# A change to a kernel

A Trainium2 kernel in Tile for eight cores. Each change is traced through the code before it is run; then its result is given, and at the end why.

## The inputs

From the reference program:

~~~python
D_MODEL = 1024
BATCH = 1
SEQ = 2048
DEPTH = 1
GRID_W = 64
CTX_LEN = 256
N_FOURIER_GROUPS = 4
FOURIER_GROUP_DIM = 128
FOURIER_WIDTH = N_FOURIER_GROUPS * FOURIER_GROUP_DIM
NA_HEADS = 8
HEAD_DIM = 64
NA_WIDTH = NA_HEADS * HEAD_DIM
IN_WIDTH = FOURIER_WIDTH + 3 * NA_WIDTH
WIN_ROWS = 8
WIN_COLS = 16
N_BRANCHES = 2
D_FF = 4 * D_MODEL
ROPE_THETA = 10000.0
NORM_EPS = 1e-6
N_MOD = 6
kernel_name = "hybrid_fourier_natten_dit_block"
_drawn_inputs = setup_float32
def setup_float32(seed: int = 0) -> dict:
    key = jax.random.key(0)
    ks = jax.random.split(key, 20)
    nrm = lambda k, shape, s: jax.random.normal(k, shape, jnp.float32) * s
    return {
        "x": nrm(ks[0], (BATCH, SEQ, D_MODEL), 1.0),
        "c": nrm(ks[1], (BATCH, D_MODEL), 1.0),
        "ctx": nrm(ks[2], (BATCH, CTX_LEN, D_MODEL), 1.0),
        "c_ctx": nrm(ks[3], (D_MODEL,), 1.0),
        "w_ada": nrm(ks[4], (DEPTH, D_MODEL, N_MOD * D_MODEL), D_MODEL ** -0.5),
        "b_ada": nrm(ks[5], (DEPTH, N_MOD * D_MODEL), 0.02),
        "norm1_g": 1.0 + nrm(ks[6], (DEPTH, D_MODEL), 0.02),
        "norm2_g": 1.0 + nrm(ks[7], (DEPTH, D_MODEL), 0.02),
        "w_in": nrm(ks[8], (DEPTH, D_MODEL, IN_WIDTH), D_MODEL ** -0.5),
        "q_norm_g": 1.0 + nrm(ks[9], (DEPTH, HEAD_DIM), 0.02),
        "k_norm_g": 1.0 + nrm(ks[10], (DEPTH, HEAD_DIM), 0.02),
        "rpb": nrm(ks[11], (DEPTH, NA_HEADS, 2 * WIN_ROWS - 1, 2 * WIN_COLS - 1), 0.1),
        "w_branch_gate": nrm(ks[12], (DEPTH, D_MODEL, N_BRANCHES * D_MODEL), D_MODEL ** -0.5),
        "w_fourier_out": nrm(ks[13], (DEPTH, FOURIER_WIDTH, D_MODEL), FOURIER_WIDTH ** -0.5),
        "w_attn_out": nrm(ks[14], (DEPTH, NA_WIDTH, D_MODEL), NA_WIDTH ** -0.5),
        "w_out": nrm(ks[15], (DEPTH, D_MODEL, D_MODEL), D_MODEL ** -0.5),
        "w_mlp1": nrm(ks[16], (DEPTH, D_MODEL, D_FF), D_MODEL ** -0.5),
        "w_mlp2": nrm(ks[17], (DEPTH, D_FF, D_MODEL), D_FF ** -0.5),
    }
def setup_float32(seed=0):
    import zlib
    import numpy as np
    out = dict(_drawn_inputs(seed))
    spreads = {}
    factors = {'norm1_g': 8.0, 'norm2_g': 3.38, 'q_norm_g': 8.0, 'k_norm_g': 8.0, 'rpb': 8.0}
    for name, (base, spread) in spreads.items():
        noise = np.random.default_rng([zlib.crc32(name.encode()), seed]).standard_normal(out[name].shape)
        drawn = base * np.exp(spread * noise) if base else spread * noise
        out[name] = __import__('jax').numpy.asarray(drawn.astype(out[name].dtype))
    for name, factor in factors.items():
        out[name] = (out[name] * factor).astype(out[name].dtype)
    return out
def setup_inputs():
    return {k: jnp.asarray(v).astype(jnp.bfloat16) for k, v in setup_float32(0).items()}
~~~

## The kernel

This version passes the check below. Parts that the changes do not touch are left out, as marked.

~~~python
import numpy as np
import concourse.bass as bass
from concourse import mybir
BF = mybir.dt.bfloat16
F16 = mybir.dt.float16
F32 = mybir.dt.float32
ALU = mybir.AluOpType
AF = mybir.ActivationFunctionType
KB = 1024
GROUPS = [list(range(8))]
ENGINES = {getattr(mybir.EngineType, e) for e in ("PE", "SP", "Pool", "DVE", "Activation")}
def input_shard_spec():
    eight = ("core_a", "core_b", "hbm")
    return {
        "ctx": (None, eight, None),
        "rpb": (None, eight, None, None),
    }
def _tables():
    p = np.arange(128)
    ident = np.eye(128, dtype=np.float16)
    block = (p[:, None] // 16 == p[None, :] // 16).astype(np.float16)
    d = np.arange(128)[:, None]
# ... lines 23 to 31 left out
    colmask = np.where(col_ok, 0.0, -30000.0)
    rho = np.arange(9)
    row_ok = (rho[None] >= a[:, None]) & (rho[None] < a[:, None] + 8)
    inner = np.where(row_ok[:, :, None] & col_ok[:, None, :], 0.0, -30000.0).reshape(128, 576)
# ... lines 36 to 40 left out
    ang = 2 * np.pi * ((n[None, :, :, :, None] * k[:, None, None, None, :]) % 2048) / 2048
    cs_t = (np.stack([np.cos(ang), np.sin(ang)], 4) / 32.0).reshape(8, 128, 4096).astype(np.float16)
    i = p % 16
    freq = 10000.0 ** (-(2.0 * i) / 32.0)
    t = np.arange(256)
    rope = np.zeros((8, 128, 4, 256), np.float16)
    for r in range(8):
        ar = freq[:, None] * (16 * (t // 128) + 2 * r + t % 128 // 64)[None]
        ac = freq[:, None] * (t % 64)[None]
        rope[r, :, 0], rope[r, :, 1] = np.cos(ar), np.sin(ar)
        rope[r, :, 2], rope[r, :, 3] = np.cos(ac), np.sin(ac)
    flip = np.zeros((128, 128), np.float16)
    flip[p, a * 64 + 63 - c] = 1.0
    return consts, masks, cs_t, rope, flip
def kernel(tc, ins, outs):
# ... lines 56 to 60 left out
    t_rope = nc.inline_tensor(rope_np, name="t_rope")
    t_flip = nc.inline_tensor(flip_np, name="t_flip")
    w_in = ins["w_in"][0].rearrange("(k p) n -> p k n", p=128)
# ... lines 64 to 70 left out
    b_ada = ins["b_ada"]
    out = outs[0][0].rearrange("(t r p) n -> p r t n", r=8, t=2)
    with (
        tc.sbuf_pool(name="sb", bufs=1) as pool,
        tc.psum_pool(name="ps", bufs=1) as pp,
        tc.tile_pool(name="dr", bufs=1, space=bass.MemoryType.DRAM) as dpool,
        tc.manual_schedule(engines=ENGINES),
    ):
        cnt = [0]
        def S(name, shape, dt, off):
            cnt[0] += 1
            return pool.tile(shape, dt, name=f"{name}_{cnt[0]}", offset=int(off * KB))
        def mm(shape, dt=F32):
            return pp.tile(shape, dt, name="mm", tag="mm", bufs=3)
        def big(shape, dt=F32):
            return pp.tile(shape, dt, name="big", tag="big", bufs=2)
        def aux(shape, dt=F32):
            return pp.tile(shape, dt, name="aux", tag="aux", bufs=1)
        def after(inst, other, why):
            tc.add_manual_dep(
                inst.ins, other.ins.name,
                mybir.DependencyInfo(mybir.DependencyClass.Sync, mybir.DependencyReason.DATA), reason=why,
            )
        chain = []
        def load(dst, src, behind=None):
            d = nc.sync.dma_start(out=dst, in_=src)
            if behind is not None:
                after(d, behind, "the exchange goes first")
            elif len(chain) >= 2:
                after(d, chain[-2], "short DMA queue")
            chain.append(d)
            return d
        xt = S("xt", [128, 2, 1024], BF, 160)
        hxT = S("hxT", [128, 8, 288], F16, 164)
        qT = S("qT", [128, 8, 256], F16, 168.5)
        kT = S("kT", [128, 8, 288], F16, 172.5)
        vT = S("vT", [64, 8, 288], F16, 177)
        th = S("th", [128, 16, 256], F16, 181.5)
        cst = S("cst", [128, 512], F16, 189.5)
        ident, block, rtab, ones = (cst[:, 128 * i : 128 * i + 128] for i in range(4))
        msk = S("msk", [128, 640], F16, 190.5)
        colmask, inner = msk[:, 0:64], msk[:, 64:640]
# ... lines 113 to 120 left out
        gn = S("gn", [128, 64], F32, sm + 0.8125)
        gqk = S("gqk", [128, 16], F32, sm + 0.625)
        modA = S("modA", [128, 16], F32, sm + 0.6875)
        st = S("st", [128, 16], F32, sm + 0.75)
# ... lines 125 to 129 left out
        gn_r = S("gn_r", [64, 128], BF, sm + 1.5)
        gq_r = S("gq_r", [8, 16], BF, sm + 1.75)
# ... lines 132 to 134 left out
        pid = nc.sync.partition_id()
# ... lines 136 to 141 left out
        rps = S("rps", [15, 31], BF, 56.25)
        nc.scalar.dma_start(out=ct[:], in_=ins["ctx"][0])
        nc.scalar.dma_start(out=cst[:], in_=t_consts[:, :])
        nc.scalar.dma_start(out=gn_r[0:8], in_=ins["norm1_g"][0].rearrange("(r c) -> r c", r=8))
        nc.scalar.dma_start(out=gn_r[8:16], in_=ins["norm2_g"][0].rearrange("(r c) -> r c", r=8))
        nc.scalar.dma_start(out=gn_r[16:64], in_=b_ada[0].rearrange("(r c) -> r c", r=48))
        nc.scalar.dma_start(out=gq_r[0:4], in_=ins["q_norm_g"][0].rearrange("(j i) -> j i", j=4))
        nc.scalar.dma_start(out=gq_r[4:8], in_=ins["k_norm_g"][0].rearrange("(j i) -> j i", j=4))
        nc.scalar.dma_start(out=rps[:], in_=ins["rpb"][0, 0])
        nc.gpsimd.memset(qT[64:128], 0.0)
        nc.gpsimd.memset(kT[64:128], 0.0)
        win = {}
        for idx, g in enumerate((2, 1, 3, 0)):
            win[g] = S("win", [128, 8, 512], BF, 8 * idx)
        chain.append(nc.sync.dma_start(out=win[3][:, 0:4], in_=w_in[:, 0:4, 1536:2048]))
        nc.vector.memset(epsb[:, 0:1], 1e-6)
# ... lines 158 to 162 left out
        ) as cc:
# ... lines 164 to 181 left out
            first = cc.last_trigger
            cc.wait_inc(s_ad1, n, acquire=[ad1all[:]])
            load(win[3][:, 4:8], w_in[:, 4:8, 1536:2048], behind=first)
            rope = S("rope", [128, 4, 256], F16, 157)
            nc.sync.dma_start(out=rope[:], in_=t_rope[bass.ds(pid, 1)][0])
            load(win[2][:], w_in[:, :, 1024:1536])
            load(win[1][:], w_in[:, :, 512:1024])
            rpd = dpool.tile([15, 128], BF, name="rpd")
            nc.gpsimd.memset(rp[:], 0.0)
            nc.gpsimd.tensor_copy(rp[:, 48:79], rps[:])
            nc.sync.dma_start(out=rpd[:], in_=rp[:])
# ... lines 193 to 200 left out
            wg = [S("wg", [128, 8, 512], BF, off) for off in (64, 72, 80, 88)]
            load(wg[0][:], w_gate[:, :, 0:512])
            grep = S("grep", [8, 8, 16], BF, 61)
            nc.vector.tensor_copy(grep[:], gq_r[:].unsqueeze(1).to_broadcast([8, 8, 16]))
            pg = aux([128, 72])
            nc.tensor.matmul(pg[:, 0:64], lhsT=gn_r[:], rhs=ident[0:64, 0:64], start=True, stop=True)
            nc.tensor.matmul(
                pg[:, 64:72], lhsT=grep[:].rearrange("p a b -> p (a b)"), rhs=ident[0:8, 0:8], start=True, stop=True
            )
# ... lines 210 to 217 left out
            )
            nc.scalar.activation(out=sq[0:32], in_=ct[:], func=AF.Square, accum_out=st[0:32, 2:3])
            nc.vector.tensor_copy(gn[:], pg[:, 0:64])
            nc.vector.tensor_copy(gqk[:, 0:4], pg[:, 64:68])
            nc.vector.tensor_scalar(out=gqk[:, 4:8], in0=pg[:, 68:72], scalar1=8.0, scalar2=None, op0=ALU.mult)
            nc.vector.tensor_scalar(out=gqk[:, 8:16], in0=gqk[:, 0:8], scalar1=-1.0, scalar2=None, op0=ALU.mult)
# ... lines 224 to 233 left out
            px = [mm([128, 4, 256], F16) for _ in range(2)]
            pc = mm([128, 8, 32], F16)
            for t in range(2):
                for k in range(8):
# ... lines 238 to 240 left out
            for k in range(8):
                nc.tensor.transpose(pc[:, k], ch[:, 128 * k : 128 * k + 128], ident[0:32, 0:32])
            shf = ad1all[:, 0:4].rearrange("p r m c -> p (r m) c")
            scl = ad1all[:, 4:8].rearrange("p r m c -> p (r m) c")
# ... lines 245 to 270 left out
            pat = "R (S i) j c -> S (i j) R c"
            vr = S("vr", [128, 4, 288], F16, 150)
            pv4 = [big([128, 2, 512]) for _ in range(2)]
            for k in range(8):
                for j in range(4):
                    nc.tensor.matmul(
                        pv4[j // 2][:, j % 2, 0:288], lhsT=win[3][:, k].rearrange("p (q j) -> p j q", j=4)[:, j],
                        rhs=hxT[:, k], start=k == 0, stop=k == 7,
                    )
            for h in range(2):
                nc.scalar.copy(vr[:, 2 * h : 2 * h + 2], pv4[h][:, :, 0:288])
            wperm, tabs = {}, {}
            def permute(g, off):
                wperm[g] = S("wperm", [128, 8, 4, 8, 16], BF, off)
                for k in range(8):
                    nc.vector.tensor_copy(
                        wperm[g][:, k].rearrange("p j h i -> p h j i"),
                        win[g][:, k].rearrange("p (h j i) -> p h j i", h=8, j=4),
                    )
            def tables(w):
                T0 = S("T0", [128, 4, 256], F16, 48 + 4 * w)
                T1 = S("T1", [128, 4, 256], F16, 50 + 4 * w)
                for a in range(2):
                    for T, jj, src, neg in ((T0, 0, 0, 0), (T0, 1, 1, 1), (T1, 0, 1, 0), (T1, 1, 0, 0)):
                        j = 2 * a + jj
                        nc.gpsimd.tensor_scalar(
                            out=T[:, j], in0=rope[:, 2 * a + src],
                            scalar1=gqk[:, 8 * neg + 4 * w + j : 8 * neg + 4 * w + j + 1], scalar2=None, op0=ALU.mult,
                        )
                tabs[w] = (T0, T1)
            permute(2, 32)
            tables(1)
            n = cc.remote_dma_broadcast_einops(vT[:], vr[:], remote_sem=s_v, rearrange=pat)
            cc.wait_inc(s_v, n, acquire=[vT[:]])
            tables(0)
            permute(1, 40)
            def project(w, g):
                nt = 288 if w else 256
                raw = S("raw", [128, 4, nt], F16, 128 if w else 130.5)
                sqk = S("sqk", [128, 4, nt], BF, 133 if w else 135.5)
                wp = wperm[g][:].rearrange("p k j h i -> p k j (h i)")
                if w:
                    pk = [mm([128, nt]) for _ in range(3)] + [aux([128, nt])]
                    for k in range(8):
                        for j in range(4):
                            nc.tensor.matmul(
                                pk[j][:], lhsT=wp[:, k, j], rhs=hxT[:, k, 0:nt], start=k == 0, stop=k == 7
                            )
                for j in range(4):
                    if w:
                        ps = pk[j]
                    else:
                        ps = big([128, nt])
                        for k in range(8):
                            nc.tensor.matmul(ps[:], lhsT=wp[:, k, j], rhs=hxT[:, k, 0:nt], start=k == 0, stop=k == 7)
                    nc.scalar.copy(raw[:, j], ps[:])
                    nc.vector.tensor_tensor(out=sqk[:, j], in0=raw[:, j], in1=raw[:, j], op=ALU.mult)
                    if not w and j == 1:
                        rotate(1, *kp)
                return raw, sqk, nt
            def rotate(w, raw, sqk, nt):
                pss = aux([128, nt])
                for j in range(4):
                    nc.tensor.matmul(pss[:], lhsT=block, rhs=sqk[:, j], start=j == 0, stop=j == 3)
                lnv = S("lnv", [128, nt], F32, 138)
                rst = S("rst", [128, nt], F16, 139.25 if w else 140)
                nc.scalar.activation(out=lnv[:], in_=pss[:], func=AF.Ln, bias=epsb[:, 1:2])
                nc.scalar.activation(out=rst[:], in_=lnv[:], func=AF.Exp, scale=-0.5)
                T0, T1 = tabs[w]
                ro = S("ro", [128, 2, 2, nt], F16, 141 if w else 143.5)
                for hf, T in ((0, T0), (1, T1)):
                    m0 = S("m0", [128, 4, 256], F16, 146 + 2 * hf)
                    nc.vector.tensor_tensor(out=m0[:], in0=raw[:, :, 0:256], in1=T[:], op=ALU.mult)
                    mv = m0[:].rearrange("p (a b) t -> p a b t", b=2)
                    nc.vector.tensor_tensor(out=ro[:, :, hf, 0:256], in0=mv[:, :, 0], in1=mv[:, :, 1], op=ALU.add)
                if w:
                    for j in range(4):
                        nc.vector.tensor_scalar(
                            out=ro[:, j // 2, j % 2, 256:288], in0=raw[:, j, 256:288],
                            scalar1=gqk[:, 4 + j : 5 + j], scalar2=None, op0=ALU.mult,
                        )
                rv = ro[:].rearrange("p a b t -> p (a b) t")
                nc.vector.tensor_tensor(
                    out=rv, in0=rv, in1=rst[:].unsqueeze(1).to_broadcast([128, 4, nt]), op=ALU.mult
                )
                if w:
                    n = cc.remote_dma_broadcast_einops(kT[0:64], rv, remote_sem=s_k, rearrange=pat)
                    cc.wait_inc(s_k, n, acquire=[kT[0:64]])
                else:
                    n = cc.remote_dma_broadcast_einops(qT[0:64], rv, remote_sem=s_q, rearrange=pat)
                    cc.wait_inc(s_q, n, acquire=[qT[0:64]])
            fT = S("fT", [128, 4, 256], F16, 152.5)
            def four(g):
                ps = mm([128, 256])
                for k in range(8):
                    nc.tensor.matmul(
                        ps[:], lhsT=win[0][:, k, 128 * g : 128 * g + 128], rhs=hxT[:, k, 0:256],
                        start=k == 0, stop=k == 7,
                    )
                nc.scalar.copy(fT[:, g], ps[:])
            def gate(m):
                ps = mm([128, 256])
                for k in range(8):
                    nc.tensor.matmul(
                        ps[:], lhsT=wg[m // 4][:, k, 128 * (m % 4) : 128 * (m % 4) + 128], rhs=hxT[:, k, 0:256],
                        start=k == 0, stop=k == 7,
                    )
                nc.scalar.activation(out=th[:, m], in_=ps[:], func=AF.Tanh, scale=0.5)
            kp = project(1, 2)
            qp = project(0, 1)
            four(0)
            rotate(0, *qp)
# ... lines 383 to 395 left out
            n = cc.remote_dma_broadcast_einops(pall[:], pq[:], remote_sem=s_p, repeat="R p a f -> S p R a f")
            cc.wait_inc(s_p, n, acquire=[pall[:]])
            p_sent = cc.last_trigger
            load(wg[1][:], w_gate[:, :, 512:1024], behind=p_sent)
# ... lines 400 to 410 left out
            for h in range(2):
                load(wo[:, :, 512 * h : 512 * h + 512], w_out[:, :, 512 * h : 512 * h + 512])
            ptb = big([128, 2, 8, 64])
            for h in range(2):
                nc.tensor.matmul(
                    ptb[:, h, 0:7].rearrange("p a b -> p (a b)"), lhsT=flip[:],
                    rhs=tbf[:, 7 * h : 7 * h + 7].rearrange("p a b -> p (a b)"), start=True, stop=True,
                )
            tb = S("tb", [128, 14, 64], F16, 20)
            nc.scalar.copy(tb[:].rearrange("p (h a) b -> p h a b", h=2), ptb[:, :, 0:7])
            bE = {}
            for e, (t, i0) in enumerate(((0, 6), (1, 4), (14, 2), (15, 0))):
                bE[t] = S("bE", [128, 768], F16, 1.75 + 1.5 * e)
                nc.vector.memset(bE[t][:, 512:768], 0.0)
                nc.vector.tensor_tensor(
                    out=bE[t][:, 0:512].rearrange("p (a b) -> p a b", a=8), in0=tb[:, i0 : i0 + 8],
                    in1=colmask.unsqueeze(1).to_broadcast([128, 8, 64]), op=ALU.add,
                )
            bI = S("bI", [128, 832], F16, 0)
            nc.vector.memset(bI[:, 512:768], 0.0)
            for c0, c1, i0 in ((0, 512, 0), (512, 576, 768)):
                nc.vector.tensor_tensor(
                    out=bI[:, i0 : i0 + c1 - c0],
                    in0=tb[:, 2 + c0 // 64 : 2 + c1 // 64].rearrange("p a b -> p (a b)"), in1=inner[:, c0:c1],
                    op=ALU.add,
                )
            gate(0)
            gate(1)
# ... lines 439 to 443 left out
            def geom(t):
                edge = t in bE
                return edge, 768 if edge else 832, min(max(t - 2, 0), 12)
# ... lines 447 to 492 left out
            def flip_p(t):
                edge, nk, b0 = geom(t)
                pr = live[t]
                pt = mm([128, 7, 128], F16)
                nu = 6 if edge else 7
                for u in range(nu):
                    nc.tensor.transpose(pt[:, u], pr[:, 128 * u : 128 * u + 128], ident)
                pT = S("pT", [128, 7, 128], F16, 19.5 + 1.75 * (t % 2))
                nc.vector.tensor_copy(pT[:, 0:nu], pt[:, 0:nu])
                live[t] = pT
# ... lines 503 to 519 left out
            def seq(e):
                ps = mm([128, 512])
                for h, (c0, c1) in enumerate(((0, 260), (260, 512))):
                    for r in range(8):
                        nc.tensor.matmul(
                            ps[:, c0:c1], lhsT=csb[:, r, e, h], rhs=pall[:, r, e, c0:c1], start=r == 0, stop=r == 7
                        )
                nc.scalar.copy(eo[e][:], ps[:])
            def spread(t):
                ab = S("ab", [128, 512], F16, 34 + t)
                nc.vector.tensor_tensor(
                    out=ab[:], in0=eo[0][:], in1=eo[1][:], op=ALU.subtract if t else ALU.add
                )
                A = ab[:, 0:260].rearrange("p (g l) -> p g l", g=4)
                B = ab[:, 260:512].rearrange("p (g l) -> p g l", g=4)
                yf = S("yf", [128, 4, 128], F16, 36 + t)
                nc.vector.tensor_copy(yf[:, :, 0:65:64], A[:, :, 0:65:64])
                nc.vector.tensor_tensor(out=yf[:, :, 1:64], in0=A[:, :, 1:64], in1=B, op=ALU.subtract)
                full = yf[:]
                rev = bass.AP(full.tensor, full.offset + 127, [full.ap[0], [128, 4], [-1, 63]])
                nc.vector.tensor_tensor(out=rev, in0=A[:, :, 1:64], in1=B, op=ALU.add)
                return yf
            def flip_y(t, yf):
                pt = mm([128, 4, 128], F16)
                for g in range(4):
                    nc.tensor.transpose(pt[:, g], yf[:, g], ident)
                nc.scalar.copy(yfT[:, :, 128 * t : 128 * t + 128], pt[:])
            uf = S("uf", [128, 8, 256], F16, 40)
            def merge_f(m):
                ps = mm([128, 256])
                for k in range(4):
                    nc.tensor.matmul(
                        ps[:], lhsT=fo[:, k, 128 * m : 128 * m + 128], rhs=yfT[:, k], start=k == 0, stop=k == 3
                    )
                nc.vector.scalar_tensor_tensor(
                    out=uf[:, m], in0=th[:, m], scalar=1.0, in1=ps[:], op0=ALU.add, op1=ALU.mult
                )
            gb = S("gb", [128, 2, 1024], F32, 48)
            def gains(w):
                dg = S("dg", [128, 8, 128], F16, 44)
                col, f = ((0, 0.5), (3, 1.0))[w]
                for k in range(8):
                    nc.vector.tensor_scalar(
                        out=dg[:, k], in0=ident, scalar1=ad2all[:, col, k : k + 1], scalar2=f, op0=ALU.mult,
                        op1=ALU.mult,
                    )
                for h in range(2):
                    ps = mm([128, 512])
                    nc.tensor.matmul(
                        ps[:], lhsT=ones, rhs=dg[:, 4 * h : 4 * h + 4].rearrange("p a b -> p (a b)"),
                        start=True, stop=True,
                    )
                    nc.scalar.copy(gb[:, w, 512 * h : 512 * h + 512], ps[:])
            mod2 = S("mod2", [128, 8], F32, 61.5)
            def finish_ada():
                a2 = ad2all[:].rearrange("p m k -> p (m k)")
                nc.vector.tensor_tensor(out=a2, in0=a2, in1=gn[:, 32:64], op=ALU.add)
                nc.vector.scalar_tensor_tensor(
                    out=mod2[:], in0=ad2all[:, 2], scalar=1.0, in1=gn[:, 8:16], op0=ALU.add, op1=ALU.mult
                )
            def ada2():
                pa = mm([128, 8])
                for m in range(4):
# ... lines 583 to 591 left out
                )
                cc.wait_inc(s_ad2, n, acquire=[ad2all[:]])
            fill = {t: [lambda t=t: gate(t + 2)] for t in range(12)}
            fill[6].append(lambda: seq(0))
            fill[7].append(lambda: seq(1))
            yfs = {}
            fill[8].append(lambda: yfs.update({0: spread(0), 1: spread(1)}))
            fill[9].append(lambda: flip_y(0, yfs[0]))
            fill[10].append(lambda: flip_y(1, yfs[1]))
            fill[11].append(ada2)
            fill[12] = [lambda: merge_f(0)]
            fill[13] = [lambda: merge_f(1)]
            fill[14] = [lambda: merge_f(2), finish_ada]
            fill[15] = [lambda: merge_f(3), lambda: merge_f(4), lambda: gains(0)]
# ... lines 606 to 614 left out
            )
            cc.wait_inc(s_y, n, acquire=[yrecv[:]])
            y_sent = cc.last_trigger
            w1, w2 = [], {}
            for g in range(8):
                w1.append(S("w1", [128, 8, 512], BF, (64, 72, 96, 112, 120, 80, 104, 88)[g]))
                load(w1[g][:], w_1[:, :, 512 * g : 512 * g + 512], behind=y_sent if g == 4 else None)
            gate(14)
            gate(15)
            nc.scalar.preload_act_table_set("natural_log_exp_and_others")
            for m in range(5, 8):
                merge_f(m)
            gains(1)
            yaT = S("yaT", [128, 4, 256], F16, 38)
# ... lines 629 to 647 left out
        x2 = S("x2", [128, 2, 1024], F16, 172.5)
# ... lines 649 to 654 left out
        def hidden(m, t0, t1):
            nt = t1 - t0
            ps = mm([128, nt])
            for k in range(8):
                nc.tensor.matmul(
                    ps[:], lhsT=w1[m // 4][:, k, 128 * (m % 4) : 128 * (m % 4) + 128], rhs=h2T[:, k, t0:t1],
                    start=k == 0, stop=k == 7,
                )
            rl = S("rl", [128, 256], BF, 186.5 + 0.5 * (m % 2))
            nc.scalar.activation(out=rl[:, 0:nt], in_=ps[:], func=AF.Relu)
            nc.vector.tensor_tensor(out=aT[m // 8][:, m % 8, t0:t1], in0=rl[:, 0:nt], in1=rl[:, 0:nt], op=ALU.mult)
        def wout(t, c0, c1, slot):
            ps = big([128, c1 - c0])
            for k in range(8):
                nc.tensor.matmul(
                    ps[:], lhsT=mg[:, k, 128 * t : 128 * t + 128], rhs=wo[:, k, c0:c1], start=k == 0, stop=k == 7
                )
            of = S("of", [128, c1 - c0], F16, 180.5 + c0 / 512)
            nc.vector.tensor_tensor(out=of[:], in0=ps[:], in1=gb[:, 0, c0:c1], op=ALU.mult)
            nc.vector.tensor_tensor(out=x2[:, t, c0:c1], in0=of[:], in1=xt[:, t, c0:c1], op=ALU.add)
            sq = S("sq2", [128, c1 - c0], F16, 176.5 + 2 * t + c0 / 512)
            nc.scalar.activation(
                out=sq[:], in_=x2[:, t, c0:c1], func=AF.Square, accum_out=st[:, 3 + slot : 4 + slot]
            )
        def norm(t, slots):
            c = 3 + slots[0]
            for e in slots[1:]:
                nc.vector.tensor_tensor(
                    out=st[:, c : c + 1], in0=st[:, c : c + 1], in1=st[:, 3 + e : 4 + e], op=ALU.add
                )
            r_ = st[:, 10 + t : 11 + t]
            nc.scalar.activation(out=r_, in_=st[:, c : c + 1], func=AF.Ln, scale=1.0 / 1024, bias=epsb[:, 0:1])
            nc.scalar.activation(out=r_, in_=r_, func=AF.Exp, scale=-0.5)
            xh2 = S("xh2", [128, 1024], F16, 182.5 + 2 * t)
            nc.vector.tensor_scalar(out=xh2[:], in0=x2[:, t], scalar1=r_, scalar2=None, op0=ALU.mult)
            return xh2
        def flip_x(t, xh2):
            pt = [mm([128, 4, 128], F16) for _ in range(2)]
            for k in range(8):
                nc.tensor.transpose(pt[k // 4][:, k % 4], xh2[:, 128 * k : 128 * k + 128], ident)
            return pt
        def shift(t, pt):
            for k in range(4):
                nc.vector.tensor_scalar(
                    out=h2T[:, k, 128 * t : 128 * t + 128], in0=pt[0][:, k], scalar1=mod2[:, k : k + 1],
                    scalar2=ad2all[:, 1, k : k + 1], op0=ALU.mult, op1=ALU.add,
                )
                j = 4 + k
                nc.scalar.activation(
                    out=h2T[:, j, 128 * t : 128 * t + 128], in_=pt[1][:, k], func=AF.Identity,
                    scale=mod2[:, j : j + 1], bias=ad2all[:, 1, j : j + 1],
                )
        def hidden_tok(t, g):
            ps = big([128, 512])
            for k in range(8):
                nc.tensor.matmul(
                    ps[:], lhsT=h2T[:, k, 128 * t : 128 * t + 128], rhs=w1[g][:, k], start=k == 0, stop=k == 7
                )
            rt = S("rt", [128, 512], BF, 56 + g)
            nc.scalar.activation(out=rt[:], in_=ps[:], func=AF.Relu)
            at = S("at", [128, 512], BF, (187.5 if t else 58) + g)
            nc.vector.tensor_tensor(out=at[:], in0=rt[:], in1=rt[:], op=ALU.mult)
            toks[t, g] = at
        def flip_a(t):
            for g in range(2):
                pt = mm([128, 4, 128], BF)
                for u in range(4):
                    nc.tensor.transpose(pt[:, u], toks[t, g][:, 128 * u : 128 * u + 128], identb)
                nc.vector.tensor_copy(aT[0][:, 4 * g : 4 * g + 4, 128 * t : 128 * t + 128], pt[:])
# ... lines 724 to 726 left out
        wout(0, 0, 512, 0)
        wout(0, 512, 1024, 1)
        wout(1, 0, 512, 2)
        xa = norm(0, (0, 1))
        wout(1, 512, 768, 3)
        pa = flip_x(0, xa)
        wout(1, 768, 1024, 4)
        shift(0, pa)
        xb = norm(1, (2, 3, 4))
        hidden_tok(0, 0)
        pb = flip_x(1, xb)
        shift(1, pb)
        hidden_tok(0, 1)
        flip_a(0)
        hidden_tok(1, 0)
        hidden_tok(1, 1)
        for m in range(8, 12):
            hidden(m, 0, 256)
        flip_a(1)
        for m in range(12, 32):
# ... lines 747 to 749 left out
        with tc.collective(replica_groups=GROUPS, shared_outs=[o[:] for o in orecv], sems=5) as cc:
            for q, (h, c0, c1, t) in enumerate(pieces):
# ... lines 752 to 762 left out
                n = cc.remote_dma_broadcast_einops(orecv[q][:], ob[:], remote_sem=cc.sems[q], repeat="R p f -> S p R f")
                cc.wait_inc(cc.sems[q], n, acquire=[orecv[q][:]])
                nc.sync.dma_start(out=out[:, :, t, cs_], in_=orecv[q][:])
~~~

## The check

Each version is built for the chip and then run in the instruction-level simulator with its race detector on. The run must end, and the outputs must be finite and agree with the reference within bounds. A version can fail by a data race, a semaphore race, a deadlock, NaN or inf, wrong values, a read of memory that it has not written, or a refusal by the build. The simulator fills memory that was never written with NaN and refuses most reads of bytes that still belong to an earlier tile. Tile gives a tile its slot at its first write; tiles of one tag take their slots in the order in which the code first writes them, while other ready work may be reordered; a deadlock over slots is found when the kernel is built.

## Change 1, to the kernel above

~~~diff
--- before.py
+++ after.py
@@ -42,13 +42,10 @@
     cs_t = (np.stack([np.cos(ang), np.sin(ang)], 4) / 32.0).reshape(8, 128, 4096).astype(np.float16)
     i = p % 16
     freq = 10000.0 ** (-(2.0 * i) / 32.0)
-    t = np.arange(256)
-    rope = np.zeros((8, 128, 4, 256), np.float16)
+    rope = np.zeros((8, 128, 2, 68), np.float16)
     for r in range(8):
-        ar = freq[:, None] * (16 * (t // 128) + 2 * r + t % 128 // 64)[None]
-        ac = freq[:, None] * (t % 64)[None]
-        rope[r, :, 0], rope[r, :, 1] = np.cos(ar), np.sin(ar)
-        rope[r, :, 2], rope[r, :, 3] = np.cos(ac), np.sin(ac)
+        ang = freq[:, None] * np.concatenate([2 * r + np.array([0, 1, 16, 17]), np.arange(64)])[None]
+        rope[r, :, 0], rope[r, :, 1] = np.cos(ang), np.sin(ang)
     flip = np.zeros((128, 128), np.float16)
     flip[p, a * 64 + 63 - c] = 1.0
     return consts, masks, cs_t, rope, flip
@@ -142,18 +139,20 @@
         rps = S("rps", [15, 31], BF, 56.25)
         nc.scalar.dma_start(out=ct[:], in_=ins["ctx"][0])
         nc.scalar.dma_start(out=cst[:], in_=t_consts[:, :])
-        nc.scalar.dma_start(out=gn_r[0:8], in_=ins["norm1_g"][0].rearrange("(r c) -> r c", r=8))
-        nc.scalar.dma_start(out=gn_r[8:16], in_=ins["norm2_g"][0].rearrange("(r c) -> r c", r=8))
-        nc.scalar.dma_start(out=gn_r[16:64], in_=b_ada[0].rearrange("(r c) -> r c", r=48))
-        nc.scalar.dma_start(out=gq_r[0:4], in_=ins["q_norm_g"][0].rearrange("(j i) -> j i", j=4))
-        nc.scalar.dma_start(out=gq_r[4:8], in_=ins["k_norm_g"][0].rearrange("(j i) -> j i", j=4))
-        nc.scalar.dma_start(out=rps[:], in_=ins["rpb"][0, 0])
+        nc.gpsimd.dma_start(out=gq_r[0:4], in_=ins["q_norm_g"][0].rearrange("(j i) -> j i", j=4))
+        nc.gpsimd.dma_start(out=gq_r[4:8], in_=ins["k_norm_g"][0].rearrange("(j i) -> j i", j=4))
+        nc.gpsimd.dma_start(out=gn_r[0:8], in_=ins["norm1_g"][0].rearrange("(r c) -> r c", r=8))
+        nc.gpsimd.dma_start(out=gn_r[8:16], in_=ins["norm2_g"][0].rearrange("(r c) -> r c", r=8))
+        nc.gpsimd.dma_start(out=gn_r[16:64], in_=b_ada[0].rearrange("(r c) -> r c", r=48))
         nc.gpsimd.memset(qT[64:128], 0.0)
         nc.gpsimd.memset(kT[64:128], 0.0)
         win = {}
         for idx, g in enumerate((2, 1, 3, 0)):
             win[g] = S("win", [128, 8, 512], BF, 8 * idx)
-        chain.append(nc.sync.dma_start(out=win[3][:, 0:4], in_=w_in[:, 0:4, 1536:2048]))
+        chain.append(nc.sync.dma_start(out=win[2][:, 0:4], in_=w_in[:, 0:4, 1024:1536]))
+        rope = S("rope", [128, 2, 68], F16, 157)
+        nc.sync.dma_start(out=rope[:], in_=t_rope[bass.ds(pid, 1)][0])
+        nc.sync.dma_start(out=rps[:], in_=ins["rpb"][0, 0])
         nc.vector.memset(epsb[:, 0:1], 1e-6)
         nc.vector.memset(epsb[:, 1:2], 64e-6)
         with tc.collective(
@@ -181,11 +180,9 @@
             )
             first = cc.last_trigger
             cc.wait_inc(s_ad1, n, acquire=[ad1all[:]])
-            load(win[3][:, 4:8], w_in[:, 4:8, 1536:2048], behind=first)
-            rope = S("rope", [128, 4, 256], F16, 157)
-            nc.sync.dma_start(out=rope[:], in_=t_rope[bass.ds(pid, 1)][0])
-            load(win[2][:], w_in[:, :, 1024:1536])
+            load(win[2][:, 4:8], w_in[:, 4:8, 1024:1536], behind=first)
             load(win[1][:], w_in[:, :, 512:1024])
+            load(win[3][:], w_in[:, :, 1536:2048])
             rpd = dpool.tile([15, 128], BF, name="rpd")
             nc.gpsimd.memset(rp[:], 0.0)
             nc.gpsimd.tensor_copy(rp[:, 48:79], rps[:])
@@ -200,13 +197,6 @@
                 nc.sync.dma_start(out=tbf[64 * a : 64 * a + 64], in_=src)
             wg = [S("wg", [128, 8, 512], BF, off) for off in (64, 72, 80, 88)]
             load(wg[0][:], w_gate[:, :, 0:512])
-            grep = S("grep", [8, 8, 16], BF, 61)
-            nc.vector.tensor_copy(grep[:], gq_r[:].unsqueeze(1).to_broadcast([8, 8, 16]))
-            pg = aux([128, 72])
-            nc.tensor.matmul(pg[:, 0:64], lhsT=gn_r[:], rhs=ident[0:64, 0:64], start=True, stop=True)
-            nc.tensor.matmul(
-                pg[:, 64:72], lhsT=grep[:].rearrange("p a b -> p (a b)"), rhs=ident[0:8, 0:8], start=True, stop=True
-            )
             sq = S("sq", [128, 1024], F16, 130)
             sqx = S("sqx", [128, 1024], F16, 136)
             xh = S("xh", [128, 2, 1024], F16, 132)
@@ -217,10 +207,6 @@
                 accum_out=st[:, 1:2],
             )
             nc.scalar.activation(out=sq[0:32], in_=ct[:], func=AF.Square, accum_out=st[0:32, 2:3])
-            nc.vector.tensor_copy(gn[:], pg[:, 0:64])
-            nc.vector.tensor_copy(gqk[:, 0:4], pg[:, 64:68])
-            nc.vector.tensor_scalar(out=gqk[:, 4:8], in0=pg[:, 68:72], scalar1=8.0, scalar2=None, op0=ALU.mult)
-            nc.vector.tensor_scalar(out=gqk[:, 8:16], in0=gqk[:, 0:8], scalar1=-1.0, scalar2=None, op0=ALU.mult)
             for a, b, pn in ((0, 2, 128), (2, 3, 32)):
                 nc.scalar.activation(
                     out=st[0:pn, a:b], in_=st[0:pn, a:b], func=AF.Ln, scale=1.0 / 1024, bias=epsb[0:pn, 0:1]
@@ -233,6 +219,9 @@
             nc.vector.tensor_scalar(out=ch[:], in0=ct[:], scalar1=st[0:32, 2:3], scalar2=None, op0=ALU.mult)
             px = [mm([128, 4, 256], F16) for _ in range(2)]
             pc = mm([128, 8, 32], F16)
+            grep = S("grep", [8, 8, 16], BF, 61)
+            nc.vector.tensor_copy(grep[:], gq_r[:].unsqueeze(1).to_broadcast([8, 8, 16]))
+            pg = aux([128, 72])
             for t in range(2):
                 for k in range(8):
                     nc.tensor.transpose(
@@ -240,6 +229,21 @@
                     )
             for k in range(8):
                 nc.tensor.transpose(pc[:, k], ch[:, 128 * k : 128 * k + 128], ident[0:32, 0:32])
+            nc.tensor.matmul(pg[:, 0:64], lhsT=gn_r[:], rhs=ident[0:64, 0:64], start=True, stop=True)
+            nc.tensor.matmul(
+                pg[:, 64:72], lhsT=grep[:].rearrange("p a b -> p (a b)"), rhs=ident[0:8, 0:8], start=True, stop=True
+            )
+            wperm, tabs = {}, {}
+            def permute(g, ks):
+                for k in ks:
+                    nc.vector.tensor_copy(
+                        wperm[g][:, k].rearrange("p j h i -> p h j i"),
+                        win[g][:, k].rearrange("p (h j i) -> p h j i", h=8, j=4),
+                    )
+            for g, off in ((2, 32), (1, 40)):
+                wperm[g] = S("wperm", [128, 8, 4, 8, 16], BF, off)
+            permute(2, range(4))
+            nc.vector.tensor_copy(gn[:], pg[:, 0:64])
             shf = ad1all[:, 0:4].rearrange("p r m c -> p (r m) c")
             scl = ad1all[:, 4:8].rearrange("p r m c -> p (r m) c")
             adl = ad1all[:].rearrange("p r m c -> p (r m) c")
@@ -268,65 +272,69 @@
                     out=hxT[:, 4 + k, 0:256], in_=px[1][:, k], func=AF.Identity, scale=modA[:, 4 + k : 5 + k],
                     bias=shf[:, 4 + k, 0:1],
                 )
+            permute(2, range(4, 8))
+            nc.vector.tensor_copy(gqk[:, 0:4], pg[:, 64:68])
+            nc.vector.tensor_scalar(out=gqk[:, 4:8], in0=pg[:, 68:72], scalar1=8.0, scalar2=None, op0=ALU.mult)
+            nc.vector.tensor_scalar(out=gqk[:, 8:16], in0=gqk[:, 0:8], scalar1=-1.0, scalar2=None, op0=ALU.mult)
+            permute(1, range(8))
             pat = "R (S i) j c -> S (i j) R c"
-            vr = S("vr", [128, 4, 288], F16, 150)
-            pv4 = [big([128, 2, 512]) for _ in range(2)]
-            for k in range(8):
-                for j in range(4):
-                    nc.tensor.matmul(
-                        pv4[j // 2][:, j % 2, 0:288], lhsT=win[3][:, k].rearrange("p (q j) -> p j q", j=4)[:, j],
-                        rhs=hxT[:, k], start=k == 0, stop=k == 7,
-                    )
-            for h in range(2):
-                nc.scalar.copy(vr[:, 2 * h : 2 * h + 2], pv4[h][:, :, 0:288])
-            wperm, tabs = {}, {}
-            def permute(g, off):
-                wperm[g] = S("wperm", [128, 8, 4, 8, 16], BF, off)
-                for k in range(8):
-                    nc.vector.tensor_copy(
-                        wperm[g][:, k].rearrange("p j h i -> p h j i"),
-                        win[g][:, k].rearrange("p (h j i) -> p h j i", h=8, j=4),
-                    )
             def tables(w):
                 T0 = S("T0", [128, 4, 256], F16, 48 + 4 * w)
                 T1 = S("T1", [128, 4, 256], F16, 50 + 4 * w)
                 for a in range(2):
                     for T, jj, src, neg in ((T0, 0, 0, 0), (T0, 1, 1, 1), (T1, 0, 1, 0), (T1, 1, 0, 0)):
                         j = 2 * a + jj
-                        nc.gpsimd.tensor_scalar(
-                            out=T[:, j], in0=rope[:, 2 * a + src],
-                            scalar1=gqk[:, 8 * neg + 4 * w + j : 8 * neg + 4 * w + j + 1], scalar2=None, op0=ALU.mult,
-                        )
+                        if a:
+                            angle = rope[:, src, 4:68].unsqueeze(1).to_broadcast([128, 4, 64])
+                        else:
+                            angle = rope[:, src, 0:4].unsqueeze(2).to_broadcast([128, 4, 64])
+                        o = T[:, j].rearrange("p (r c) -> p r c", r=4)
+                        gain = gqk[:, 8 * neg + 4 * w + j : 8 * neg + 4 * w + j + 1]
+                        if w:
+                            nc.scalar.activation(out=o, in_=angle, func=AF.Copy, scale=gain)
+                        else:
+                            nc.gpsimd.tensor_scalar(out=o, in0=angle, scalar1=gain, scalar2=None, op0=ALU.mult)
                 tabs[w] = (T0, T1)
-            permute(2, 32)
             tables(1)
-            n = cc.remote_dma_broadcast_einops(vT[:], vr[:], remote_sem=s_v, rearrange=pat)
-            cc.wait_inc(s_v, n, acquire=[vT[:]])
             tables(0)
-            permute(1, 40)
+            vr = S("vr", [128, 4, 288], F16, 150)
+            def project_v(j):
+                ps = mm([128, 288])
+                for k in range(8):
+                    nc.tensor.matmul(
+                        ps[:], lhsT=win[3][:, k].rearrange("p (q j) -> p j q", j=4)[:, j], rhs=hxT[:, k],
+                        start=k == 0, stop=k == 7,
+                    )
+                nc.scalar.copy(vr[:, j], ps[:])
+                if j == 3:
+                    n = cc.remote_dma_broadcast_einops(vT[:], vr[:], remote_sem=s_v, rearrange=pat)
+                    cc.wait_inc(s_v, n, acquire=[vT[:]])
             def project(w, g):
                 nt = 288 if w else 256
                 raw = S("raw", [128, 4, nt], F16, 128 if w else 130.5)
                 sqk = S("sqk", [128, 4, nt], BF, 133 if w else 135.5)
                 wp = wperm[g][:].rearrange("p k j h i -> p k j (h i)")
                 if w:
-                    pk = [mm([128, nt]) for _ in range(3)] + [aux([128, nt])]
+                    pk = [big([128, 2, 512]) for _ in range(2)]
                     for k in range(8):
                         for j in range(4):
                             nc.tensor.matmul(
-                                pk[j][:], lhsT=wp[:, k, j], rhs=hxT[:, k, 0:nt], start=k == 0, stop=k == 7
+                                pk[j // 2][:, j % 2, 0:nt], lhsT=wp[:, k, j], rhs=hxT[:, k, 0:nt],
+                                start=k == 0, stop=k == 7,
                             )
+                    for h in range(2):
+                        rh = raw[:, 2 * h : 2 * h + 2]
+                        nc.scalar.copy(rh, pk[h][:, :, 0:nt])
+                        nc.vector.tensor_tensor(out=sqk[:, 2 * h : 2 * h + 2], in0=rh, in1=rh, op=ALU.mult)
+                    return raw, sqk, nt
                 for j in range(4):
-                    if w:
-                        ps = pk[j]
-                    else:
-                        ps = big([128, nt])
-                        for k in range(8):
-                            nc.tensor.matmul(ps[:], lhsT=wp[:, k, j], rhs=hxT[:, k, 0:nt], start=k == 0, stop=k == 7)
+                    ps = mm([128, nt])
+                    for k in range(8):
+                        nc.tensor.matmul(ps[:], lhsT=wp[:, k, j], rhs=hxT[:, k, 0:nt], start=k == 0, stop=k == 7)
                     nc.scalar.copy(raw[:, j], ps[:])
+                    if j == 0:
+                        rotate(1, *kp)
                     nc.vector.tensor_tensor(out=sqk[:, j], in0=raw[:, j], in1=raw[:, j], op=ALU.mult)
-                    if not w and j == 1:
-                        rotate(1, *kp)
                 return raw, sqk, nt
             def rotate(w, raw, sqk, nt):
                 pss = aux([128, nt])
@@ -376,10 +384,39 @@
                         start=k == 0, stop=k == 7,
                     )
                 nc.scalar.activation(out=th[:, m], in_=ps[:], func=AF.Tanh, scale=0.5)
+            bE = {}
+            bI = S("bI", [128, 832], F16, 0)
+            def bias_tables():
+                ptb = big([128, 2, 8, 64])
+                for h in range(2):
+                    nc.tensor.matmul(
+                        ptb[:, h, 0:7].rearrange("p a b -> p (a b)"), lhsT=flip[:],
+                        rhs=tbf[:, 7 * h : 7 * h + 7].rearrange("p a b -> p (a b)"), start=True, stop=True,
+                    )
+                tb = S("tb", [128, 14, 64], F16, 20)
+                nc.scalar.copy(tb[:].rearrange("p (h a) b -> p h a b", h=2), ptb[:, :, 0:7])
+                for e, (t, i0) in enumerate(((0, 6), (1, 4), (14, 2), (15, 0))):
+                    bE[t] = S("bE", [128, 768], F16, 1.75 + 1.5 * e)
+                    nc.vector.memset(bE[t][:, 512:768], 0.0)
+                    nc.vector.tensor_tensor(
+                        out=bE[t][:, 0:512].rearrange("p (a b) -> p a b", a=8), in0=tb[:, i0 : i0 + 8],
+                        in1=colmask.unsqueeze(1).to_broadcast([128, 8, 64]), op=ALU.add,
+                    )
+                nc.vector.memset(bI[:, 512:768], 0.0)
+                for c0, c1, i0 in ((0, 512, 0), (512, 576, 768)):
+                    nc.vector.tensor_tensor(
+                        out=bI[:, i0 : i0 + c1 - c0],
+                        in0=tb[:, 2 + c0 // 64 : 2 + c1 // 64].rearrange("p a b -> p (a b)"), in1=inner[:, c0:c1],
+                        op=ALU.add,
+                    )
             kp = project(1, 2)
             qp = project(0, 1)
+            project_v(0)
+            rotate(0, *qp)
+            for j in range(1, 4):
+                project_v(j)
+            bias_tables()
             four(0)
-            rotate(0, *qp)
             four(1)
             four(2)
             four(3)
@@ -410,32 +447,6 @@
             wo = S("wo", [128, 8, 1024], BF, 144)
             for h in range(2):
                 load(wo[:, :, 512 * h : 512 * h + 512], w_out[:, :, 512 * h : 512 * h + 512])
-            ptb = big([128, 2, 8, 64])
-            for h in range(2):
-                nc.tensor.matmul(
-                    ptb[:, h, 0:7].rearrange("p a b -> p (a b)"), lhsT=flip[:],
-                    rhs=tbf[:, 7 * h : 7 * h + 7].rearrange("p a b -> p (a b)"), start=True, stop=True,
-                )
-            tb = S("tb", [128, 14, 64], F16, 20)
-            nc.scalar.copy(tb[:].rearrange("p (h a) b -> p h a b", h=2), ptb[:, :, 0:7])
-            bE = {}
-            for e, (t, i0) in enumerate(((0, 6), (1, 4), (14, 2), (15, 0))):
-                bE[t] = S("bE", [128, 768], F16, 1.75 + 1.5 * e)
-                nc.vector.memset(bE[t][:, 512:768], 0.0)
-                nc.vector.tensor_tensor(
-                    out=bE[t][:, 0:512].rearrange("p (a b) -> p a b", a=8), in0=tb[:, i0 : i0 + 8],
-                    in1=colmask.unsqueeze(1).to_broadcast([128, 8, 64]), op=ALU.add,
-                )
-            bI = S("bI", [128, 832], F16, 0)
-            nc.vector.memset(bI[:, 512:768], 0.0)
-            for c0, c1, i0 in ((0, 512, 0), (512, 576, 768)):
-                nc.vector.tensor_tensor(
-                    out=bI[:, i0 : i0 + c1 - c0],
-                    in0=tb[:, 2 + c0 // 64 : 2 + c1 // 64].rearrange("p a b -> p (a b)"), in1=inner[:, c0:c1],
-                    op=ALU.add,
-                )
-            gate(0)
-            gate(1)
             yout = S("yout", [128, 16, 64], F16, 27)
             live = {}
             prs = [S("pr", [128, 896], F16, 16 + 1.75 * i) for i in range(2)]
@@ -559,7 +570,7 @@
                 dg = S("dg", [128, 8, 128], F16, 44)
                 col, f = ((0, 0.5), (3, 1.0))[w]
                 for k in range(8):
-                    nc.vector.tensor_scalar(
+                    nc.gpsimd.tensor_scalar(
                         out=dg[:, k], in0=ident, scalar1=ad2all[:, col, k : k + 1], scalar2=f, op0=ALU.mult,
                         op1=ALU.mult,
                     )
@@ -591,18 +602,17 @@
                     repeat="R p f -> S p R f",
                 )
                 cc.wait_inc(s_ad2, n, acquire=[ad2all[:]])
-            fill = {t: [lambda t=t: gate(t + 2)] for t in range(12)}
+            fill = {t: [lambda t=t: gate(t)] for t in range(16)}
             fill[6].append(lambda: seq(0))
             fill[7].append(lambda: seq(1))
             yfs = {}
-            fill[8].append(lambda: yfs.update({0: spread(0), 1: spread(1)}))
+            fill[8] += [ada2, lambda: yfs.update({0: spread(0), 1: spread(1)})]
             fill[9].append(lambda: flip_y(0, yfs[0]))
             fill[10].append(lambda: flip_y(1, yfs[1]))
-            fill[11].append(ada2)
-            fill[12] = [lambda: merge_f(0)]
-            fill[13] = [lambda: merge_f(1)]
-            fill[14] = [lambda: merge_f(2), finish_ada]
-            fill[15] = [lambda: merge_f(3), lambda: merge_f(4), lambda: gains(0)]
+            fill[12].append(finish_ada)
+            fill[13].append(lambda: gains(0))
+            fill[14].append(lambda: merge_f(0))
+            fill[15].append(lambda: merge_f(1))
             for t in range(16):
                 flip_p(t)
                 if t < 14:
@@ -619,10 +629,8 @@
             for g in range(8):
                 w1.append(S("w1", [128, 8, 512], BF, (64, 72, 96, 112, 120, 80, 104, 88)[g]))
                 load(w1[g][:], w_1[:, :, 512 * g : 512 * g + 512], behind=y_sent if g == 4 else None)
-            gate(14)
-            gate(15)
             nc.scalar.preload_act_table_set("natural_log_exp_and_others")
-            for m in range(5, 8):
+            for m in range(2, 8):
                 merge_f(m)
             gains(1)
             yaT = S("yaT", [128, 4, 256], F16, 38)
@@ -663,7 +671,7 @@
             rl = S("rl", [128, 256], BF, 186.5 + 0.5 * (m % 2))
             nc.scalar.activation(out=rl[:, 0:nt], in_=ps[:], func=AF.Relu)
             nc.vector.tensor_tensor(out=aT[m // 8][:, m % 8, t0:t1], in0=rl[:, 0:nt], in1=rl[:, 0:nt], op=ALU.mult)
-        def wout(t, c0, c1, slot):
+        def wout(t, c0, c1, slot, between=None):
             ps = big([128, c1 - c0])
             for k in range(8):
                 nc.tensor.matmul(
@@ -671,6 +679,8 @@
                 )
             of = S("of", [128, c1 - c0], F16, 180.5 + c0 / 512)
             nc.vector.tensor_tensor(out=of[:], in0=ps[:], in1=gb[:, 0, c0:c1], op=ALU.mult)
+            if between is not None:
+                between()
             nc.vector.tensor_tensor(out=x2[:, t, c0:c1], in0=of[:], in1=xt[:, t, c0:c1], op=ALU.add)
             sq = S("sq2", [128, c1 - c0], F16, 176.5 + 2 * t + c0 / 512)
             nc.scalar.activation(
@@ -685,13 +695,15 @@
             r_ = st[:, 10 + t : 11 + t]
             nc.scalar.activation(out=r_, in_=st[:, c : c + 1], func=AF.Ln, scale=1.0 / 1024, bias=epsb[:, 0:1])
             nc.scalar.activation(out=r_, in_=r_, func=AF.Exp, scale=-0.5)
-            xh2 = S("xh2", [128, 1024], F16, 182.5 + 2 * t)
-            nc.vector.tensor_scalar(out=xh2[:], in0=x2[:, t], scalar1=r_, scalar2=None, op0=ALU.mult)
-            return xh2
-        def flip_x(t, xh2):
+        xh2 = [S("xh2", [128, 1024], F16, 182.5 + 2 * t) for t in range(2)]
+        def scaled(t):
+            nc.vector.tensor_scalar(
+                out=xh2[t][:], in0=x2[:, t], scalar1=st[:, 10 + t : 11 + t], scalar2=None, op0=ALU.mult
+            )
+        def flip_x(t):
             pt = [mm([128, 4, 128], F16) for _ in range(2)]
             for k in range(8):
-                nc.tensor.transpose(pt[k // 4][:, k % 4], xh2[:, 128 * k : 128 * k + 128], ident)
+                nc.tensor.transpose(pt[k // 4][:, k % 4], xh2[t][:, 128 * k : 128 * k + 128], ident)
             return pt
         def shift(t, pt):
             for k in range(4):
@@ -726,24 +738,24 @@
         nc.vector.tensor_copy(identb[:], ident)
         wout(0, 0, 512, 0)
         wout(0, 512, 1024, 1)
-        wout(1, 0, 512, 2)
-        xa = norm(0, (0, 1))
+        norm(0, (0, 1))
+        wout(1, 0, 512, 2, between=lambda: scaled(0))
         wout(1, 512, 768, 3)
-        pa = flip_x(0, xa)
-        wout(1, 768, 1024, 4)
-        shift(0, pa)
-        xb = norm(1, (2, 3, 4))
+        pa = flip_x(0)
+        wout(1, 768, 1024, 4, between=lambda: shift(0, pa))
+        norm(1, (2, 3, 4))
+        scaled(1)
         hidden_tok(0, 0)
-        pb = flip_x(1, xb)
+        pb = flip_x(1)
         shift(1, pb)
         hidden_tok(0, 1)
+        hidden_tok(1, 0)
         flip_a(0)
-        hidden_tok(1, 0)
         hidden_tok(1, 1)
-        for m in range(8, 12):
+        for m in range(8, 10):
             hidden(m, 0, 256)
         flip_a(1)
-        for m in range(12, 32):
+        for m in range(10, 32):
             hidden(m, 0, 256)
         pieces = [(0, 0, 512, 0), (0, 0, 512, 1), (1, 0, 512, 0), (1, 0, 256, 1), (1, 256, 512, 1)]
         orecv = [S("orecv", [128, 8, c1 - c0], BF, 64 + 8 * q) for q, (_, c0, c1, _) in enumerate(pieces)]
~~~

### Trace

1. Hunks in diff order.
 - `_tables`: rope becomes [8,128,2,68].
 - Prologue: small loads move to gpsimd; `rope` (157 KiB) and `rps` go early on sync. The first half-load becomes win[2].
 - Loads: win[2] second half, then win[1], win[3].
 - `grep`, `pg` (tag aux) move after px/pc. `permute` is split and moved up (wperm at 32 and 40). gqk writes follow hxT.
 - `tables` reads broadcast views; w=1 runs on scalar with `AF.Copy`.
 - `project_v` uses mm; the K projection uses big; Q uses mm; `rotate(1)` runs at j==0.
 - `bias_tables` moves ahead of `four(0)`.
 - `gains` multiplies on gpsimd. Fill lists change: gate(t) for 0..15, ada2 at 8, finish_ada at 12, gains(0) at 13, merges at 14 and 15.
 - Tail: `between`, an `xh2` list, `scaled`, reordered token blocks.

2. Does the small rope table hold the same angles? Old row angle: t=0 gives 2r, t=64 gives 2r+1, t=128 gives 16+2r, t=255 gives 17+2r. The new first four entries are `2 * r + np.array([0, 1, 16, 17])`, and each is spread over 64 columns by `unsqueeze(2)`. The column angle is t%64, now entries 4..67 repeated over four rows. The output view `p (r c) -> p r c` has r=4, c=64. Old index `2 * a + src` selected row or column by a and cos or sin by src; the new branch does the same. Reassigning `ang` comes after `cs_t` used it, and `flip` uses a, c and p only. Values agree.

3. Who writes what `tables` reads? `rope` is written by the early sync DMA; `pid` is defined before it. gqk columns 0:4, 4:8 and 8:16 are written on DVE before `tables(1)` in code. Source and target are SBUF for both engines. The scalar form computes `func(scale * in)`, with the scale a [128,1] fp32 column; the Trainium skill allows per-partition pointers for scale. Copy sits in every table set. This closes as legal.

4. Do the gpsimd loads complete before use? gn_r rows 0:8, 8:16, 16:64 cover all 64 partitions; gq_r rows 0:4 and 4:8 cover 8. `grep` and the pg matmuls read the same tiles, so Tile draws the waits. No dtype changes in these bf16 loads. rps is loaded before `tensor_copy(rp[:, 48:79], rps[:])`, and on sync it precedes the rpd store that depends on it, so no queue cycle arises.

5. Load chain: chain = [win2a]; win2b waits on `first`; win[1] waits on chain[-2] = win2a; win[3] waits on win2b. The first permute trips, k=0..3, need win2a alone. Trips 4..7 need win2b, which follows the ad1 trigger. That trigger is earlier in code than those DVE copies, so DVE holds nothing it needs. win[1] is fully loaded before the last permute's k=7 read.

6. PSUM tags early: px takes two mm slots and pc the third. pg takes aux. All PE writes of these come before DVE's reads, and pg's second reader (gqk) comes before `pss` takes aux. `pg[:, 64:72]` with start clears bits in the bank, but the first matmul is already complete and clears no data. Closed.

7. K projection: `pk` is two [128,2,512] fp32 tiles, 4096 bytes each, two banks per tile. pk[j//2][:, j%2, 0:288] starts each j in its own bank: j=0 bank 0 of tile 0, j=3 bank 1 of tile 1. Four interleaved groups therefore share no zero region. Total banks: mm 3, big 4, aux 1, which is 8.

8. Can Q and V lock up in program order? Q trips j=0,1,2 take the three mm slots; j=3 needs j=0's copy, which ACT issues before `rotate(1)`'s Ln. Ln waits for pss, which PE issues straight after j=0. project_v(0) needs j=1's copy, which follows Ln and Exp. No cycle. `kp` is assigned before `project(0, 1)` runs. sqk for j=0 is on DVE after the rotate work, and rotate(0) reads all four sqk after that. For w=1, raw and sqk halves h=0,1 cover j=0..3.

9. Do the new lifetimes overlap? vr is 4*288*2 = 2304 bytes, 150 to 152.25 KiB; m0 ends at 150, fT begins at 152.5. wperm spans 32..40 and 40..48. T0/T1 span 48..56, and rps starts at 56.25. K raw 128..130.25, Q raw 130.5..132.5, sqk 133..135.25 and 135.5..137.5: disjoint. Nothing printed uses 157 while rope lives, apart from wo at 144..160, loaded after `tables`. The tiles of the ada1 block are left out.

10. `bias_tables`: bI (0) and bE (1.75..7.75) lie on win[2], whose last reader is the permute. tb (20..21.75) lies on win[3], whose last reader is project_v(3), before it. win[0] at 24..32 is untouched, so four(0) still reads its weights. tbf is filled earlier. The loads of flip and msk are in lines left out, so no finding can rest on them. ptb takes a big slot after pk is copied.

11. Exchange order is now k, q, v, p on every core. s_k, s_q, s_v and s_p stay separate, each with its wait and acquire. project_v sends only at j==3, with vr written for j=0..3. No semaphore gains a second meaning.

12. Fills: gate(0..15) covers th once each; merge_f(0) and (1) run at 14 and 15, after flip_y at 9 and 10, and `range(2, 8)` completes the eight. ada2 at 8 precedes finish_ada at 12, then gains(0) at 13 reads the finished ad2all. seq(0) and seq(1) precede spread. dg at 44..46 misses uf at 40..44. ada2's body is partly left out.

13. gains on gpsimd: ident, ad2all and dg are SBUF; the PSUM evacuation stays on scalar, so the no-PSUM rule is kept. The second use of dg waits for the first matmuls through Tile's release. ad2all's declaration is left out.

14. Tail: norm(0) follows both wout(0) calls, writing st column 10. scaled(0) runs inside wout(1,0,512), reading x2[:,0], complete. `pa` is bound before the lambda shift(0, pa) is called; the `of` read of big precedes it. norm(1) sums columns 5, 6, 7, written by slots 2, 3, 4. xh2 spans 182.5..186.5; `of` ends at 182.5.

15. Tail slots: pa takes two mm, freed by shift(0) before pb. hidden_tok(1,0) reads h2T after shift(1). Its rt at 56 waits for the earlier rt's reader. flip_a(0) and flip_a(1) read toks already made, and aT[0] fills before the later consumer. hidden covers 8..31 with none repeated.

16. No printed line fails. The riskiest new access is the early write of tb, bI and bE over win tiles; it is closed by project_v and permute having issued their last reads earlier. The remaining risk sits in unseen tiles near 157 and 32, in ada2's earlier slot, and in the unseen flip and mask loads. The forecast is a pass.

Verdict before the run: it passes the check (chance of passing: 77 in 100).

### Result

The version passed the check.

## Why change 1 passed

A near version deadlocked:

~~~text
concourse.bass_interp.DeadlockException: Deadlock detected!
Tile bI_56_311 (needed by I-499, InstMemset from kernel.py::405) is waiting for a slot of tag 'offset=60416 bytes=1664 bufs=1 align_bytes=32' of pool 'sb' (bufs=1); live tiles on the bytes of that tag's free slots: yrecv_9_112.
If tiles on the same bytes must be live at the same time, give one of them other bytes, for example with offset= or a larger ring window.
Core 0, ins I-500, InstTensorTensor from kernel.py::407 deadlocked waiting for instruction I-499, InstMemset from kernel.py::405 to start in instruction I-500
[cut]
~~~

From that version to this one:

~~~diff
--- before.py
+++ after.py
@@ -386,5 +386,5 @@
                 nc.scalar.activation(out=th[:, m], in_=ps[:], func=AF.Tanh, scale=0.5)
             bE = {}
-            bI = S("bI", [128, 832], F16, 59)
+            bI = S("bI", [128, 832], F16, 0)
             def bias_tables():
                 ptb = big([128, 2, 8, 64])
~~~

The place most likely to break was the home of `bI`, now written in `bias_tables()` before attention. `bI = S("bI", [128, 832], F16, 0)` takes 1664 bytes on the old `win[2]` (0 to 8 KiB), whose last printed reads are the copies of `permute(2, range(4, 8))`, earlier in code and dependent on nothing later. So the memset on `bI[:, 512:768]` gets its bytes, and the `bE` tiles (1.75 to 7.75 KiB) lie on the same dead tile.

The near version differs only in `59` for `0`. Its message names `offset=60416 bytes=1664`, where 60416 is 59 * 1024 and 1664 is the size of `bI`, and the live tile `yrecv_9_112`. I-499 is the memset that could not start and I-500, the add into `bI`, waited for it.

`yrecv` is the buffer of the y exchange, acquired by `cc.wait_inc(s_y, n, acquire=[yrecv[:]])` far below. The message shows that `yrecv` already holds its bytes at that memset, before the send of the y exchange. Likely the cycle closes so: `bI` needs `yrecv` released, while `yrecv` is read for the last time only after attention, which needs `bI`. The lines that declare and read `yrecv`, and the attention lines that read `bI`, are left out. The message therefore supports that `yrecv` is live and that `bI` waits for its bytes; the rest of the cycle is inferred.

The deciding rule, from the message: a tile gets its slot only when no live tile holds its bytes.

On a chip. No chip run of this version is shown, and a pass in the simulator leaves that open.

The trace in hindsight. Steps 10 and 16 decided it: `bI`, `bE` and `tb` were named as the riskiest writes and closed by the earlier last reads of `win[2]` and `win[3]`. Recounted, `bI` is 832 * 2 = 1664 bytes, the last `bE` ends at 1.75 + 4.5 + 1.5 = 7.75 KiB, and `tb` covers 20 to 21.75 KiB. Steps 9, 10, 12, 13 and 15 touch left-out lines: the tiles of the ada1 block, the `flip` and mask loads, `ada2`, the declaration of `ad2all`, the reader of `aT`. The pass settles, for the simulator, the doubts step 16 kept open: tiles near 157 and 32 KiB, `ada2` at fill 8, and the `flip` and mask loads. The trace did not look at `yrecv`.

To carry over. When a fixed-offset tile's first write moves ahead of an exchange, check that the last use of each tile written earlier on its bytes does not wait for work that needs the new tile, and above all that none of them is an exchange buffer whose release comes only after such work.
